# A change to a kernel

A Trainium2 kernel in raw Bass. Each change is traced through the code before it is run; then its result is given, and at the end why.

## The inputs

From the reference program:

~~~python
D_MODEL = 1024
BATCH = 1
SEQ = 2048
DEPTH = 1
GRID_W = 64
CTX_LEN = 256
D_HG = 512
HG_HEADS = 4
HG_DK = D_HG // HG_HEADS
HG_DV = HG_DK
HG_CHUNK = 64
D_RW = D_MODEL - D_HG
RW_HEAD = 64
RW_HEADS = D_RW // RW_HEAD
RW_DECAY_LORA = 32
RW_AAA_LORA = 32
RW_GATE_LORA = 96
HG_COLS = 5 * D_HG
RW_COLS = 3 * D_RW + 2 * RW_DECAY_LORA + RW_AAA_LORA + RW_GATE_LORA
D_IN = HG_COLS + RW_COLS
N_GROUPS = 8
EXPERTS_PER_GROUP = 8
N_EXPERTS = N_GROUPS * EXPERTS_PER_GROUP
TOP_K_INNER = 2
D_EXPERT = 512
MOE_BLOCK = 128
N_MOD = 6
DN_ALPHA = (2.0 * DEPTH) ** 0.25
DN_BETA = (8.0 * DEPTH) ** -0.25
LN_EPS = 1e-5
HEAD_NORM_EPS = 1e-6
RW_GN_EPS = 64e-5
RW_DECAY_SCALE = math.exp(-0.5)
kernel_name = "hybrid_hgrn2_rwkv7_hmoe_dit_block"
~~~

The reference program's inputs, by name, type and shape:

~~~text
x: float32 [1, 2048, 1024]
c: float32 [1, 1024]
ctx: float32 [1, 256, 1024]
c_ctx: float32 [1024]
w_mod: float32 [1, 1024, 6144]
b_mod: float32 [1, 6144]
w_in: float32 [1, 1024, 4288]
w_out: float32 [1, 1024, 1024]
hg_lb_logits: float32 [2, 2, 512]
hg_norm_w: float32 [1, 512]
rw_mu: float32 [1, 1728]
rw_w0: float32 [1, 2, 512]
rw_w_decay2: float32 [1, 2, 32, 512]
rw_a0: float32 [1, 512]
rw_w_a2: float32 [1, 32, 512]
rw_w_g2: float32 [1, 96, 512]
rw_k_k: float32 [1, 512]
rw_k_a: float32 [1, 512]
rw_r_k: float32 [1, 8, 64]
rw_gn_w: float32 [1, 512]
rw_gn_b: float32 [1, 512]
ln1_g: float32 [1, 1024]
ln1_b: float32 [1, 1024]
ln2_g: float32 [1, 1024]
ln2_b: float32 [1, 1024]
moe_w_group: float32 [1, 1024, 8]
moe_b_group: float32 [1, 8]
moe_w_router: float32 [1, 1024, 64]
moe_b_router: float32 [1, 8, 8]
moe_w_gate: float32 [1, 64, 1024, 512]
moe_w_up: float32 [1, 64, 1024, 512]
moe_w_down: float32 [1, 64, 512, 1024]
~~~

## The kernel

This version passes the check below. Parts that the changes do not touch are left out, as marked.

~~~python
import itertools
import math
from contextlib import ExitStack
import concourse.bass as bass
from concourse import mybir
F32 = mybir.dt.float32
I32 = mybir.dt.int32
U32 = mybir.dt.uint32
ALU = mybir.AluOpType
ACT = mybir.ActivationFunctionType
AX = mybir.AxisListType
P = 128
D = 1024
KD = D // P
LAT = 2048
CTX = 256
GRID_W = 64
GROUP = 256
NG = (CTX + LAT) // GROUP
D_HG = 512
HH = 4
D_RW = 512
RH = 8
NPAIR = 4
LORA = 32
GATE_LORA = 96
D_IN = 5 * D_HG + 3 * D_RW + 3 * LORA + GATE_LORA
HG_STEPS = (CTX + LAT) // 128
RW_C = 64
# ... lines 30 to 36 left out
N_TILES = LAT // P
# ... lines 38 to 44 left out
class Order:
    def __init__(self, eng, sem):
        self.eng, self.sem, self.per, self.g, self.k = eng, sem, 0, 0, 0
# ... lines 48 to 50 left out
    def link(self, ins):
        self.count(ins)
        self.eng.wait_ge(self.sem, self.g * self.per + self.k)
    def repeat(self, first, count, body):
# ... lines 55 to 57 left out
        self.per = self.k
        if count > 1:
            with self.eng.Fori(1, count) as g:
                self.g, self.k = g, 0
                body(g)
                assert self.k == self.per
def peel(eng, count, body):
    body(0)
    body(1)
    with eng.Fori(2, count) as g:
# ... lines 68 to 72 left out
    def sb(self, name, shape, dt=F32):
        return self.ctx.enter_context(self.nc.sbuf_tensor(f"{self.stage}_{name}", shape, dt))
# ... lines 75 to 82 left out
class Modulation:
    def __init__(self, nc, m, S, A, K, area):
        self.nc, self.A, self.S, self.K = nc, A, S, K
        self.cols = m.sb("c_cols", [P, 2, KD])
        self.sg = m.sb("c_sig", [P, 2, KD])
        self.cs = m.sb("c_silu", [P, KD, 2])
# ... lines 89 to 95 stand in the diff
        self.lsum = m.sb("lb_sum", [P, 2, HH])
# ... lines 97 to 103 stand in the diff
        self.places = lambda t: t.rearrange("r (b j c) -> j r b c", b=3, j=4)
    def load_c(self, sp):
        A, s = self.A, self.s
        sp.dma_start(self.cols[:, 0, :], A["c"].rearrange("a (k p) -> p (a k)", p=P)).then_inc(s["c_loaded"], 16)
        sp.dma_start(self.cols[:, 1, :], A["c_ctx"].rearrange("(k p) -> p k", p=P)).then_inc(s["c_loaded"], 16)
    def load_w(self, sp, b):
        if b > 0:
            sp.wait_ge(self.s["part_done"], b)
# ... lines 112 to 128 stand in the diff
        sp.dma_start(S["rw_lat"][:, :, GRID_W + LAT:].rearrange("t p w -> p t w"), zv).then_inc(s["pads_stored"], 16)
        sp.dma_start(S["rw_ctx"][:, :, 0:1].rearrange("t p w -> p t w"), zv[:, :, 0:1]).then_inc(s["pads_stored"], 16)
        sp.dma_start(S["rw_ctx"][:, :, CTX + 1:].rearrange("t p w -> p t w"), zv[:, :, 0:1]).then_inc(s["pads_stored"], 16)
        sp.wait_ge(s["spare_rows_set"], 1)
        sp.dma_start(S["row_list"].rearrange("(a p) o -> p a o", p=P), self.spare[:]).then_inc(s["pads_stored"], 16)
    def pool(self, pool):
        nc, K, s = self.nc, self.K, self.s
        nc.gpsimd.memset(K["half"][:], -0.5)
        nc.gpsimd.memset(K["ident"][:], 0.0).then_inc(s["pool_order"], 1)
        pool.wait_ge(s["pool_order"], 1)
# ... lines 139 to 144 stand in the diff
        for c in range(2):
            i = nc.gpsimd.iota(self.spare[:, :, 1 + c], pattern=[[0, LIST_ROWS // P]], base=4 * LAT + c, channel_multiplier=2)
        i.then_inc(s["spare_rows_set"], 1)
    def store(self, pool):
        s = self.s
        pool.wait_ge(s["rows_added"], 8)
        for j in range(4):
            pool.dma_start(self.places(self.S["mod"])[j][:, 1:3], self.row[32 * j:32 * j + 2]).then_inc(s["rows_stored"], 16)
    def act_start(self, act):
# ... lines 154 to 159 stand in the diff
        nc, s = self.nc, self.s
        act.wait_ge(s["part_done"], 1)
        act.wait_ge(s["first_zero"], 1)
        for j in (1, 3):
            q = slice(32 * j, 32 * j + 2)
# ... lines 165 to 178 stand in the diff
        nc.vector.tensor_tensor(K["lb"][:], lexp[:, :, 0, :], self.lsum[:], ALU.mult)
        nc.vector.tensor_tensor(K["omlb"][:], lexp[:, :, 1, :], self.lsum[:], ALU.mult)
    def dve_copy(self, dve):
        nc, s = self.nc, self.s
        dve.wait_ge(s["part_done"], 1)
        dve.wait_ge(s["first_zero"], 1)
        for j in (0, 2):
            q = slice(32 * j, 32 * j + 2)
            nc.vector.tensor_copy(self.first[q, :], self.acc[q, :]).then_inc(s["part_copied"], 1)
# ... lines 188 to 199 stand in the diff
        if b == 1:
            dve.wait_ge(s["row_bias_loaded"], 16 * 8)
        dve.wait_ge(s["part_done"], b + 1)
        for j in range(4):
            q = slice(32 * j, 32 * j + 2)
            nc.vector.tensor_tensor(self.row[q, b - 1, :], self.acc[q, :], self.row[q, b - 1, :], ALU.add).then_inc(s["rows_added"], 1)
    def pe(self, pe, b):
        nc, s = self.nc, self.s
        if b == 0:
            pe.wait_ge(s["silu_done"], 1)
# ... lines 210 to 213 left out
        for k in range(KD):
            if k % 2 == 0:
                pe.wait_ge(self.got[k // 2], 32 * (b + 1))
            for j in range(4):
# ... lines 218 to 226 stand in the diff
def wait(eng, sem, value):
    if not isinstance(value, int) or value > 0:
        eng.wait_ge(sem, value)
def masks(nc, m, K):
# ... lines 231 to 233 left out
    ge, only = m.sb("xor_at_least", [P, 7, RW_C]), m.sb("xor_level", [P, 6, RW_C])
# ... lines 235 to 241 left out
    def on_dve(dve):
        o = Order(dve, vo)
        nc.vector.memset(K["eps"][:], 1e-19).then_inc(act_consts_ready, 1)
        for h in range(2):
            q = slice(h * RW_C, (h + 1) * RW_C)
            nc.vector.tensor_copy(K["idc"][q, :], K["ident"][q, q]).then_inc(act_consts_ready, 1)
# ... lines 248 to 260 left out
        for l in range(6):
            o.link(nc.vector.tensor_scalar(ge[:, l, :], xf[:], float(1 << l), None, ALU.is_ge))
# ... lines 263 to 267 left out
        nc.vector.tensor_copy(K["row"][:], si[:, 0:1])
# ... lines 269 to 284 left out
def level_views(tile, d, level):
    half = 1 << level
    v = tile.rearrange("p h (b m) -> p (h b) m", m=2 * half)
# ... lines 288 to 291 left out
class HgrnScan:
    def __init__(self, nc, m, S, K):
        self.nc, self.S, self.K = nc, S, K
        sb, ps, sem = m.sb, m.ps, m.sem
# ... lines 296 to 316 left out
        s, S = self.s, self.S
# ... lines 318 to 321 left out
    def act(self, act, n, u):
        nc, s, K = self.nc, self.s, self.K
        m, full = n - HG_CTX, with_output(n, HG_CTX)
        for d in range(2):
# ... lines 326 to 328 left out
            nc.scalar.activation(self.lf[d][:], self.qkf[u][d][:, 2], ACT.Ln, bias=K["eps"][:, 0:1]).then_inc(s["logf"], 1)
# ... lines 330 to 410 left out
                    mm = nc.tensor.transpose(self.pst[:, h, :], self.ekb[dd][:, h, :], self.K["ident"][:])
# ... lines 412 to 439 left out
        nc, s, K = self.nc, self.s, self.K
# ... lines 441 to 492 left out
def rw_projection(nc, A, S, K):
    with ExitStack() as ctx:
        m = Mem(nc, ctx, "rwp")
        w_in = m.sb("w_rw", [P, KD, D_IN - 5 * D_HG])
        x = [m.sb(f"x{b}", [P, 2, D]) for b in range(2)]
# ... lines 498 to 500 left out
        hT = [m.sb(f"hT{b}", [P, KD, GROUP]) for b in range(2)]
        cols = m.sb("mod_cols", [P, 2, 2, KD])
        ro = [m.sb(f"rw_out{b}", [P, 14, GROUP]) for b in range(2)]
        tp = [m.ps(f"turned{j}", [P, 512]) for j in range(4)]
        mp = [m.ps(f"product{j}", [P, 512]) for j in range(2)]
        names = ("x_loaded0 x_loaded1 normed rstd_ready stats_ready turned hT_ready_act hT_ready_dve product_done act_freed dve_freed "
                 "rw_stored0 rw_stored1 hT_stored0 hT_stored1 dve_order cols_ready hg_w_loaded")
# ... lines 508 to 510 left out
        mod = Modulation(nc, m, S, A, K, K["w_hg"])
        outs = [(5 * D_HG + j * P, P) for j in range(12)] + [(5 * D_HG + 12 * P, GATE_LORA), (5 * D_HG + 12 * P + GATE_LORA, GATE_LORA)]
        NO = len(outs)
        dead = lambda g, o: isinstance(g, int) and g == 0 and (o < 4 or o == NO - 1)
        with nc.Block() as block:
            @block.sync
            def _(sp):
                def load_x(g, b):
                    if not (isinstance(g, int) and g < 2):
                        sp.wait_ge(s["turned"], 4 * (g - 1))
                    for u in range(2):
                        src = A["ctx"][0, u * P:(u + 1) * P, :] if isinstance(g, int) and g == 0 else A["x"][0, bass.ds((g - 1) * GROUP + u * P, P), :]
# ... lines 523 to 530 stand in the diff
                    for k in range(KD):
# ... lines 532 to 540 stand in the diff
                    sp.dma_start(K["w_hg"][:, k, :], A["w_in"][0, k * P:(k + 1) * P, 0:5 * D_HG]).then_inc(s["hg_w_loaded"], 16)
                with sp.Fori(2, NG // 2) as i:
                    load_x(2 * i + 1, 1)
                    load_x(2 * i + 2, 0)
                sp.wait_ge(s["hg_w_loaded"], 16 * KD)
                sp.wait_ge(mod.s["pads_stored"], 16 * 5)
            @block.gpsimd
            def _(pool):
                def norm(g):
# ... lines 550 to 561 stand in the diff
                    for lo, hi, rows in ((4, 12, P), (12, 13, GATE_LORA)) if ctx_group else ((0, 12, P), (12, 14, GATE_LORA)):
                        dst = S["rw_ctx"] if ctx_group else S["rw_lat"]
                        off = 1 if ctx_group else g * GROUP - GROUP + GRID_W
                        pool.dma_start(dst[lo:hi, 0:rows, bass.ds(off, GROUP)].rearrange("t p c -> p t c"),
# ... lines 566 to 578 stand in the diff
                pool.wait_ge(s["rw_stored1"], 32 * 4)
                pool.wait_ge(mod.s["rows_stored"], 16 * 4)
            @block.scalar
            def _(act):
                def turn(g, b, half, row):
                    act.wait_ge(s["cols_ready"], 1)
                    if not (isinstance(g, int) and g < 2):
                        act.wait_ge(s["product_done"], NO * (g - 1))
                        act.wait_ge(s[f"hT_stored{b}"], 16 * half)
                    for k in range(KD):
                        if k % 4 == 0:
                            act.wait_ge(s["turned"], 4 * g + k // 4 + 1)
                        nc.scalar.activation(hT[b][:, k, 0:P], tp[k // 4][:, (k % 4) * P:(k % 4 + 1) * P], ACT.Identity,
                                             bias=cols[:, row, 0, k:k + 1], scale=cols[:, row, 1, k:k + 1]).then_inc(s["hT_ready_act"], 1)
                def outputs(g, b, half):
                    for o in range(1, NO, 2):
                        act.wait_ge(s["product_done"], NO * g + o + 1)
                        if o == 1 and not (isinstance(g, int) and g < 2):
                            act.wait_ge(s[f"rw_stored{b}"], 32 * half)
                        if dead(g, o):
                            act.sem_inc(s["act_freed"], 1)
                            continue
                        width = outs[o][1]
                        nc.scalar.activation(ro[b][0:width, o, :], mp[1][0:width, 0:GROUP], ACT.Copy).then_inc(s["act_freed"], 1)
# ... lines 603 to 610 stand in the diff
                    turn(2 * i + 1, 1, i, 1)
                    outputs(2 * i, 0, i)
                    turn(2 * i + 2, 0, i + 1, 1)
                    outputs(2 * i + 1, 1, i)
                outputs(NG - 1, 0, NG // 2)
# ... lines 616 to 622 stand in the diff
                    nc.vector.bn_stats(stats[:, 1, 0, :], x[b][:, 1, 0:512])
                    o_.count(nc.vector.bn_stats(stats[:, 1, 1, :], x[b][:, 1, 512:1024]))
                    o_.link(nc.vector.bn_aggr(mv[:, 0, :], stats[:, 0, :, :]))
# ... lines 626 to 631 stand in the diff
                                                ALU.subtract, ALU.mult).then_inc(s["normed"], 1)
                def turn(g, b, half, row):
                    if not (isinstance(g, int) and g < 2):
                        dve.wait_ge(s["product_done"], NO * (g - 1))
                        dve.wait_ge(s[f"hT_stored{b}"], 16 * half)
                    for k in range(KD):
                        if k % 4 == 0:
                            dve.wait_ge(s["turned"], 4 * g + 2 + k // 4 + 1)
# ... lines 640 to 678 stand in the diff
                    for u in range(2):
                        pe.wait_ge(s["normed"], 2 * g + u + 1)
                        if not (isinstance(g, int) and g == 0):
                            pe.wait_ge(s["hT_ready_act"], 8 * g)
                            pe.wait_ge(s["hT_ready_dve"], 8 * g)
                        for k in range(KD):
                            t = nc.tensor.transpose(tp[2 * u + k // 4][:, (k % 4) * P:(k % 4 + 1) * P],
                                                    x[b][:, u, k * P:(k + 1) * P], K["ident"][:])
                            if k % 4 == 3:
                                t.then_inc(s["turned"], 1)
                def products(g, b):
                    pe.wait_ge(s["hT_ready_act"], 8 * g + 8)
                    pe.wait_ge(s["hT_ready_dve"], 8 * g + 8)
                    for o, (c0, width) in enumerate(outs):
                        if dead(g, o):
                            if o < NO - 1:
                                pe.sem_inc(s["product_done"], 1)
                            continue
                        if isinstance(g, int) and g == 0:
                            pe.wait_ge(w_loaded[0 if c0 < blocks[0][1] else 1], 16 * KD)
                        freed, each = (s["dve_freed"], s["act_freed"])[o % 2], 7
                        wait(pe, freed, each * g + o // 2)
                        for k in range(KD):
                            mm = nc.tensor.matmul(mp[o % 2][0:width, 0:GROUP], w_in[:, k, c0 - 5 * D_HG:c0 - 5 * D_HG + width], hT[b][:, k, :],
# ... lines 703 to 713 stand in the diff
                mod.pe(pe, 2)
                with pe.Fori(1, NG // 2) as i:
                    turn(2 * i + 1, 1)
                    products(2 * i, 0)
                    turn(2 * i + 2, 0)
                    products(2 * i + 1, 1)
                products(NG - 1, 0)
# ... lines 721 to 726 left out
class HgProjection:
    def __init__(self, nc, m, S, K):
        self.nc, self.S, self.K = nc, S, K
        self.w, self.hT = K["w_hg"], [m.sb(f"hT{b}", [P, KD, GROUP]) for b in range(2)]
        self.sig, self.sigg = m.sb("sig", [P, 2, 2, GROUP]), m.sb("sig_gate", [P, D_HG])
        self.qo, self.ko, self.fo = (m.sb(f"{x}_out", [P, 2, HH, P]) for x in "qkf")
        self.io, self.go = m.sb("i_out", [P, 2, D_HG]), m.sb("g_out", [P, 2, D_HG])
        self.mp = [m.ps(f"product{j}", [P, 512]) for j in range(4)]
# ... lines 735 to 743 left out
    def stores(self, pool, g, ctx_group):
        S, s = self.S, self.s
# ... lines 746 to 766 left out
        for c in range(2):
            pool.dma_start(S["hg_g"][bass.ds(g * GROUP + c * P, P), :], self.go[:, c, :]).then_inc(s["g_stored"], 16)
    def finish(self, pool):
        for n, per in (("q_stored", 4), ("z_stored", 8), ("i_stored", 4), ("g_stored", 2)):
            pool.wait_ge(self.s[n], 16 * per * NG)
    def act(self, act, g, b):
        nc, s, sig = self.nc, self.s, self.sig
        nth = 0
        for o, (kind, j, _) in enumerate(HG_OUTS):
# ... lines 776 to 786 left out
            if kind == "q":
                nc.scalar.activation(sig[:, nth % 2, 0, :], p[:, 0:GROUP], ACT.Sigmoid).then_inc(s["sig_ready"], 1)
            elif kind == "z":
                nc.scalar.activation(sig[:, nth % 2, 0, :], p[:, 0:GROUP], ACT.Sigmoid, scale=-1.0)
                nc.scalar.activation(sig[:, nth % 2, 1, :], p[:, 0:GROUP], ACT.Sigmoid).then_inc(s["sig_ready"], 3 if j == 7 and unused(g, "g") else 1)
# ... lines 792 to 794 left out
    def dve(self, dve, g, b):
        nc, s, K, sig = self.nc, self.s, self.K, self.sig
# ... lines 797 to 799 left out
        for o, (kind, j, _) in enumerate(HG_OUTS):
# ... lines 801 to 804 left out
            if kind == "q":
# ... lines 806 to 809 left out
                else:
                    nc.vector.tensor_tensor(self.qo[:, :, j, :], by_chunk(p[:, 0:GROUP]), by_chunk(sig[:, nth % 2, 0, :]), ALU.mult).then_inc(s["q_ready"], 1)
# ... lines 812 to 864 left out
N_USES, ACT_USES, DVE_USES = 11, 9, 2
XW = NPAIR * RW_C
HEAD = 2 * XW + NPAIR
ROW = HEAD + 2 * XW
class RwkvPrep:
    def __init__(self, nc, m, A, S, K):
        self.nc, self.A, self.S, self.K = nc, A, S, K
        sb, sem = m.sb, m.sem
# ... lines 873 to 894 left out
        A, s = self.A, self.s
# ... lines 896 to 921 left out
        S, s, turns = self.S, self.s, self.K["turns"]
# ... lines 923 to 948 left out
    def finish(self, sp):
        for n, per in (("g_stored", 1), ("v_stored", 4), ("w_stored0", 2), ("w_stored1", 2), ("tm_stored0", 2), ("tm_stored1", 2), ("b_stored", 1)):
            sp.wait_ge(self.s[n], 16 * per * 2 * NG)
# ... lines 952 to 967 left out
    def act(self, act, q, b):
# ... lines 969 to 1008 left out
        for d in range(2):
# ... lines 1010 to 1012 left out
            for x, src in enumerate((self.bt[d], self.pi[d])):
                row = self.w[d][:, :, HEAD + x * XW:HEAD + (x + 1) * XW].rearrange("p c (j t) -> p j c t", t=RW_C)
# ... lines 1015 to 1023 left out
    def pe(self, pe, q, b):
        nc, s, ps = self.nc, self.s, self.ps
        mix = self.mix[b]
        def emptied(i):
# ... lines 1028 to 1031 left out
            per = {"act": ACT_USES, "dve": DVE_USES}[eng]
            wait(pe, s[eng + "_emptied"], per * qq + sum(1 for x in PREP_USES[:j + 1] if x[2] == eng))
# ... lines 1034 to 1057 left out
            mm = nc.tensor.transpose(ps[1][:, t * P:(t + 1) * P], mix[:, 8 + t, :], self.K["ident"][:])
# ... lines 1059 to 1067 left out
                    mm = nc.tensor.transpose(ps[PREP_USES[use][1]][:, t * P:(t + 1) * P], (self.bt, self.pi)[i][d][:, t, :], self.K["ident"][:])
# ... lines 1069 to 1197 left out
def hg_projection_and_prep(nc, A, S, K):
    with ExitStack() as ctx:
# ... lines 1200 to 1203 left out
        halves = lambda f, eng, g: [shifted(f(eng, 2 * g + j, j), 0.5 * j, 0.5) for j in range(2)]
# ... lines 1205 to 1245 left out
class RwkvScan:
    def __init__(self, nc, m, S, K):
        self.nc, self.S, self.K = nc, S, K
        sb, sem = m.sb, m.sem
        two = lambda f: [[f(u, d) for d in range(2)] for u in range(2)]
        one = lambda name, shape: [sb(f"{name}{d}", shape) for d in range(2)]
        self.row = two(lambda v, d: sb(f"operands{v}{d}", [P, ROW]))
# ... lines 1253 to 1269 left out
    def load_rows(self, sp, m):
        for v in range(2):
            for d in range(2):
                s = self.s[d]
                wait(sp, s["grams"], 4 * m)
                sp.dma_start(self.row[v][d][:], self.S["rw_in"][d, bass.ds(2 * m + v, 1)].rearrange("n p x -> p (n x)")).then_inc(s[f"row_loaded{v}"], 16)
# ... lines 1276 to 1291 left out
    def pe(self, pe, m, u, chain_only=False):
# ... lines 1293 to 1347 left out
        def gram(d, k, v):
# ... lines 1349 to 1356 left out
            row = self.row[v][d]
# ... lines 1358 to 1402 left out
    def act(self, act, m, u, chain_only=False):
# ... lines 1404 to 1418 left out
        def ident(d):
# ... lines 1420 to 1475 left out
    def dve(self, dve, m, u, chain_only=False):
        K, V = self.K, self.nc.vector
# ... lines 1478 to 1505 left out
        def turned(d, l):
# ... lines 1507 to 1542 left out
    def turn(g):
        for u in range(2):
            k = 2 * g + u
            side_by_side(r(eng, k, u), in_gaps(h(eng, k, u)))
# ... lines 1547 to 1555 left out
                def turn(g):
                    for u in range(2):
                        k = 2 * g + u
                        if with_output(k, 1):
                            r.load_chain(sp, k - 1, 0)
                        r.load_rows(sp, k)
                        h.sync(sp, k, u)
                        if with_output(k, 1):
                            r.load_chain(sp, k - 1, 1)
# ... lines 1565 to 1596 left out
class Readout:
    def __init__(self, nc, m, A, S, K):
        self.nc, self.A, self.S, self.K = nc, A, S, K
        sb, sem = m.sb, m.sem
# ... lines 1601 to 1603 left out
        self.half = {n: sb(n, [P, D_HG]) for n in ("hg_w", "gn_w", "gn_b")}
# ... lines 1605 to 1623 left out
        self.es, self.run, self.rk = sb("both", [P, N_EXP]), K["run"], sb("rank_terms", [P, 2, N_EXP])
        self.pt = [m.ps(f"turned{j}", [P, 512]) for j in range(2)]
        self.py = [m.ps(f"projected{j}", [P, 512]) for j in range(2)]
# ... lines 1627 to 1634 left out
    def start_loads(self, sp):
        A, S, s = self.A, self.S, self.s
# ... lines 1637 to 1639 left out
        sp.dma_start(self.rows["g1"][:], S["mod"][0, 2 * D:3 * D].partition_broadcast(P)).then_inc(s["w_loaded"], 16)
# ... lines 1641 to 1653 left out
        S, s = self.S, self.s
# ... lines 1655 to 1672 left out
    def load_x(self, sp, i):
        wait(sp, self.s["residual"], i)
        sp.sem_inc(self.s["turns"], 1)
        sp.dma_start(self.x[:], self.A["x"][0, bass.ds(i * P, P), :]).then_inc(self.s["x_loaded"], 16)
# ... lines 1677 to 1693 left out
    def hg_power(self, pool, i):
# ... lines 1695 to 1698 left out
        G.tensor_tensor(self.hr[:], self.hr[:], self.K["half"][:, 0:HH], ALU.pow).then_inc(s["hg_rstd"], 1)
# ... lines 1700 to 1705 left out
    def rw_power(self, pool, i):
# ... lines 1707 to 1709 left out
        G.tensor_tensor(self.yr[:], self.yr[:], self.K["half"][:, 0:RH], ALU.pow).then_inc(s["rw_rstd"], 1)
# ... lines 1711 to 1720 left out
    def power(self, pool, i, k):
        pool.wait_ge(self.s[f"stat{k + 1}"], i + 1)
        self.nc.gpsimd.tensor_tensor(self.rstd[:, k:k + 1], self.mv[:, k, 1:2], self.K["half"][:, 0:1], ALU.pow).then_inc(self.s[f"rstd{k + 1}"], 1)
# ... lines 1724 to 1726 left out
    def v_scale(self, act, i, u):
        act.wait_ge(self.s[f"loaded{u}"], self.got(i, u))
        for h in range(RH):
            at = (h % 2) * NPAIR + h // 2
# ... lines 1731 to 1745 left out
    def exps(self, act, i):
        nc, s = self.nc, self.s
        act.wait_ge(s["neg_ready"], i + 1)
        nc.scalar.activation(self.ge[:], self.lg[:, 0:N_GRP], ACT.Exp, bias=self.ng[:, 0:1], accum_out=self.gs[:]).then_inc(s["gexp"], 1)
# ... lines 1750 to 1828 left out
        V, s, K, o = self.nc.vector, self.s, self.K, self.oc
# ... lines 1830 to 1864 left out
        V, s, K, o = self.nc.vector, self.s, self.K, self.od
# ... lines 1866 to 1874 left out
    def turn(self, pe, src, banks, dst_sem):
        for k in range(KD):
            t = self.nc.tensor.transpose(banks[k // 4][:, (k % 4) * P:(k % 4 + 1) * P], src[:, k * P:(k + 1) * P], self.K["ident"][:])
        t.then_inc(dst_sem, 1)
# ... lines 1879 to 1931 left out
                def turn(j, u):
                    if tile(j + 2) and not (isinstance(j, int) and j < 0):
                        r.load(sp, j + 2, u)
                    if tile(j):
                        r.load_x(sp, j)
                    if tile(j - 1):
                        r.store(sp, j - 1)
# ... lines 1939 to 1948 left out
                def turn(j, u):
                    if tile(j + 1):
                        r.hg_add(pool, j + 1, 1 - u)
                    if tile(j - 1):
                        r.power(pool, j - 1, 0)
                    if tile(j + 1):
                        r.hg_power(pool, j + 1)
                    if tile(j - 1):
                        r.power(pool, j - 1, 1)
                    if tile(j + 1):
                        r.rw_power(pool, j + 1)
                        r.hg_gate(pool, j + 1, 1 - u)
# ... lines 1961 to 1963 left out
                def turn(j, u):
                    if tile(j):
                        r.mix_copy(act, j)
                    if tile(j - 2):
                        r.h_copy(act, j - 2)
                    if tile(j + 1):
                        r.hg_squares(act, j + 1, 1 - u)
                        r.y_square(act, j + 1)
                        r.v_scale(act, j + 1, 1 - u)
                        r.hg_scale(act, j + 1, 1 - u)
                    if tile(j - 2):
                        r.exps(act, j - 2)
# ... lines 1976 to 1978 left out
                def turn(j, u):
                    if tile(j):
                        r.turn_mix(pe, j)
                    if tile(j - 2):
                        r.turn_h(pe, j - 2)
                    if tile(j - 3):
                        r.pe_ranks(pe, j - 3)
                    if tile(j - 2):
                        r.logits(pe, j - 2)
                    if tile(j):
                        r.project(pe, j)
# ... lines 1990 to 2015 left out
class Dispatch:
    def __init__(self, nc, m, S, K, onehot, picks, picked):
        self.nc, self.S, self.K, self.onehot, self.picks, self.pick_ps = nc, S, K, onehot, picks, picked
# ... lines 2019 to 2023 left out
        per = lambda name, dt=F32: m.sb(name, [P, 2 * N_TILES], dt)
        self.flat, self.b, self.lane, self.bi = per("flat_places"), per("block"), per("lane"), per("block_whole", I32)
        self.n = m.sb("steps_times", [P, LANES + 1])
        self.pos, self.at, self.lane_of, self.posi = (m.sb(n, [P, 2], dt) for n, dt in (("position", F32), ("lane_step", F32), ("position_lane", F32), ("position_whole", I32)))
        self.q, self.ended, self.of, self.differs = m.sb("position_block", [P, 2, 2]), m.sb("ended", [P, 4, N_EXP]), m.sb("block_of", [P, 2, 2]), m.sb("differs", [P, 2])
        self.table = m.sb("block_table", [P, 2, 2])
        self.row = m.sb("token_slots", [P, N_TILES, 2, 3], I32)
# ... lines 2031 to 2036 left out
        K = self.K
# ... lines 2038 to 2047 left out
                i = self.nc.tensor.matmul(self.ps[0:1, x:x + P], self.table[:, c, h:h + 1], self.K["ident"][:], start=True, stop=True)
# ... lines 2049 to 2056 left out
    def dve(self, dve):
        V, K, s = self.nc.vector, self.K, self.s
# ... lines 2059 to 2071 left out
        half = lambda x: (x - 1) / 2.0
# ... lines 2073 to 2077 left out
            o.link(V.tensor_scalar(self.pos[:, h:h + 1], K["row"][:], float(h * P), None, ALU.add))
# ... lines 2079 to 2086 left out
        o.link(V.scalar_tensor_tensor(c[:, 2:3], c[:, 1:2], float(N_EXP), K["row"][0:N_EXP], ALU.mult, ALU.subtract))
# ... lines 2088 to 2138 left out
    def pool(self, pool, gather):
        nc, s = self.nc, self.s
        for j in range(2):
            for c in range(2):
                nc.gpsimd.iota(self.row[:, :, j, 1 + c], pattern=[[4 * P, N_TILES]], base=2 * j + c, channel_multiplier=4)
            nc.gpsimd.iota(self.row[:, :, j, 0], pattern=[[P, N_TILES]], base=0, channel_multiplier=1).then_inc(s["rows_ready"], 1)
        pool.wait_ge(s["rows_ready"], 2)
        pool.wait_ge(s["places_ready"], 1)
        for t in range(N_TILES):
            for j in range(2):
                pool.indirect_dma_start(out=self.S["row_list"], out_offset=bass.IndirectOffsetOnAxis(ap=self.K["place"][:, 2 * t + j:2 * t + j + 1], axis=0),
                                        in_=self.row[:, t, j, :], in_offset=None).then_inc(s["scattered"], 16)
# ... lines 2151 to 2153 left out
def experts(nc, A, S, K):
    KF = D_EXP // P
    H = slice(64, P)
    with ExitStack() as ctx:
# ... lines 2158 to 2160 left out
        both = m.sb("rows_and_rowsT", [P, 2, D])
# ... lines 2162 to 2183 left out
        with nc.Block() as block:
            @block.sync
            def _(sp):
# ... lines 2187 to 2208 left out
                for c in range(2):
                    sp.dma_start(gate[c * 64:(c + 1) * 64], S["mod"][0, 5 * D + c * 512:5 * D + (c + 1) * 512].partition_broadcast(64)).then_inc(s["gate_loaded"], 16)
# ... lines 2211 to 2253 left out
            def _(act):
# ... lines 2255 to 2258 left out
                def turned(g, u):
# ... lines 2260 to 2302 left out
                        t = nc.tensor.transpose(px[j][:, k * P:(k + 1) * P], v[:, 4 * j + k, :], K["ident"][:])
# ... lines 2304 to 2320 left out
                def turn(g, u):
                    pe.wait_ge(s["hid_ready"], 2 * g + u + 1)
                    wait(pe, s["hT_ready"], 2 * g + u)
                    pe.sem_inc(s["turns"], 1)
                    v = hid[u][H].rearrange("t (p k) -> t k p", k=KF)
                    for k in range(KF):
                        i = nc.tensor.transpose(ph[:, k, :], v[:, k, :], K["ident"][H, H])
                    i.then_inc(s["h_turned"], 1)
# ... lines 2329 to 2358 left out
def combine(nc, A, S, K):
    NB = 8
    with ExitStack() as ctx:
# ... lines 2362 to 2382 left out
        with nc.Block() as block:
# ... lines 2384 to 2405 left out
                def turn(i, u):
                    diagonals(i, u)
                    if not (isinstance(i, int) and i < 2):
                        store(i - 2, (u - 2) % NB)
# ... lines 2410 to 2416 left out
            def _(pool):
                def power(i, u):
                    pool.wait_ge(s["stat"], i + 1)
                    nc.gpsimd.tensor_tensor(rstd[:, u:u + 1], mv[:, u, 1:2], K["half"][:, 0:1], ALU.pow).then_inc(s["rstd"], 1)
# ... lines 2421 to 2446 left out
                def turn(i, u):
                    if isinstance(i, int) and i == 0:
                        for t in range(3):
                            weights(t, t)
                    moments(i, u)
                    if isinstance(i, int) and i == 1:
                        dve.wait_ge(s["consts"], 32)
                    if not (isinstance(i, int) and i == 0):
                        affine(i - 1, (u - 1) % NB)
                    weights(i + 3, (u + 3) % NB)
# ... lines 2457 to 2467 left out
                def turn(i, u):
                    pe.wait_ge(loaded[u], got(i, u))
                    pe.wait_ge(s["diagonals"], i + 1)
                    wait(pe, s["total_used"], i - 3)
                    pe.sem_inc(s["turns"], 1)
                    for j in range(2):
                        q = slice(j * 512, (j + 1) * 512)
                        nc.tensor.matmul(total[u % 4][j][:], ai[:], x[u][:, q], start=True, stop=False)
                        nc.tensor.matmul(total[u % 4][j][:], dw[u % 4][:, 0, :], y[u][:, 0, q], start=False, stop=False)
                        k = nc.tensor.matmul(total[u % 4][j][:], dw[u % 4][:, 1, :], y[u][:, 1, q], start=False, stop=True)
                    k.then_inc(s["summed"], 1)
# ... lines 2479 to 2503 left out
    def sb(name, shape, dt=F32):
        return ctx.enter_context(nc.sbuf_tensor(f"const_{name}", shape, dt))
    return {"ident": sb("ident", [P, P]), "ones": sb("ones", [P, P]), "half": sb("minus_half", [P, 32]),
            "lb": sb("lb", [P, 2, HH]), "omlb": sb("one_minus_lb", [P, 2, HH]), "spare": sb("spare", [P, 32])}
def later_constants(nc, ctx):
    def sb(name, shape, dt=F32):
        return ctx.enter_context(nc.sbuf_tensor(f"const_{name}", shape, dt))
# ... lines 2511 to 2513 left out
            "row": sb("row_index", [P, 1]), "block": sb("block_expert_new", [1, 2, 2 * P], I32), "steps": sb("steps", [P, 1], I32)}
def scan_constants(nc, ctx):
    def sb(name, shape, dt=F32):
        return ctx.enter_context(nc.sbuf_tensor(f"const_{name}", shape, dt))
# ... lines 2518 to 2520 left out
def program(nc, A, out, S, stages=None):
    with ExitStack() as ctx, ExitStack() as scan_ctx, ExitStack() as hg_ctx:
        K = constants(nc, ctx)
        K["out"] = out
        with nc.allow_non_contiguous_dma(reason="vectors of a few KB laid out as columns"):
            for f in STAGES[:stages]:
                if f is rw_projection:
                    K["w_hg"] = hg_ctx.enter_context(nc.sbuf_tensor("const_w_hg", [P, KD, 5 * D_HG], F32))
# ... lines 2529 to 2540 left out
def kernel(**inputs):
# ... lines 2542 to 2545 left out
    arrays, A = {}, {}
    for name in INPUTS:
        arrays[f"in_{name}_dram"] = np.ascontiguousarray(inputs[name])
        A[name] = nc.dram_tensor(f"in_{name}_dram", arrays[f"in_{name}_dram"].shape, F32, kind="ExternalInput").ap()
# ... lines 2550 to 2552 left out
~~~

## The check

Each version is built for the chip and then run in the instruction-level simulator with its race detector on. The run must end, and the outputs must be finite and agree with the reference within bounds. A version can fail by a data race, a semaphore race, a deadlock, NaN or inf, wrong values, a read of memory that it has not written, or a refusal by the build. The simulator fills memory that was never written with NaN and refuses most reads of bytes that still belong to an earlier tile. The race detector takes semaphore waits and drains, with what follows from them, as order. Queue order serves between TensorE's matmuls and transposes, except in the row-tile case below; on another engine it does not order a compute instruction's write after an earlier compute instruction's read, whatever the distance. It also counts as data races, when nothing orders them, two engines on one PSUM bank and 32-partition quadrant, reads included; two matmuls from different row tiles of one tiling mode into one bank and quadrant; and two Pool instructions in which different Q7 cores both read or both write the same 16 partitions, the cores being counted from each operand's start partition. A wait on an engine's compute instruction covers its earlier compute instructions. Most reads of SBUF or PSUM bytes last written under another tensor's name are refused, padding included.

## Change 1, to the kernel above

~~~diff
--- before.py
+++ after.py
@@ -89,7 +89,8 @@
         self.w = area[:].rearrange("p k c -> p (k c)")[:, 0:KD * 2 * D].rearrange("p (k c) -> p k c", k=KD)
         self.row = m.sb("mod_row", [P, 2, 512])
         self.first = m.sb("first_row", [P, 512])
-        self.bias = m.sb("mod_bias", [P, 2, 2, KD])
+        self.bias = m.sb("mod_bias", [P, 2, KD])
+        self.brow, self.lrow = m.sb("bias_rows", [2 * KD, P]), m.sb("lb_rows", [4 * HH, P])
         self.lbl = m.sb("lb_logits", [P, 2, 2, HH])
         self.lmax = m.sb("lb_max", [P, 2, HH])
         self.lexp = m.sb("lb_exp", [P, 2, 2, HH])
@@ -97,7 +98,7 @@
         self.zeros = m.sb("zeros", [P, 14 * GRID_W])
         self.spare = m.sb("spare_rows", [P, LIST_ROWS // P, 3], I32)
         self.acc, self.turned = m.ps("mod_acc", [P, 512]), m.ps("mod_turned", [P, 4, P])
-        names = ("c_loaded lb_loaded bias_loaded row_bias_loaded sigmoid_done silu_done lb_max_done lb_exp_done mod_order zeros_set pool_order spare_rows_set "
+        names = ("c_loaded lb_loaded bias_loaded bias_turned lb_turned bias_copied row_bias_loaded sigmoid_done silu_done lb_max_done lb_exp_done mod_order zeros_set pool_order spare_rows_set "
                  "ident_ready first_zero pads_stored rows_stored part_done part_copied part_turned rows_added").split()
         self.s = {n: m.sem(n) for n in names}
         self.got = [m.sem(f"mod_w_loaded{j}") for j in range(4)]
@@ -112,17 +113,16 @@
         for k in range(KD):
             sp.dma_start(self.w[:, k, :], self.A["w_mod"][0, k * P:(k + 1) * P, b * 2 * D:(b + 1) * 2 * D]).then_inc(self.got[k // 2], 16)
     def load_rest(self, sp):
-        A, S, s = self.A, self.S, self.s
-        for r in range(2):
-            sp.dma_start(self.bias[:, r].rearrange("p j k -> p (j k)"), A["b_mod"][0, 0:2 * D].rearrange("(c p) -> p c", p=P)).then_inc(s["bias_loaded"], 16)
-        for d in range(2):
-            for l in range(2):
-                sp.dma_start(self.lbl[:, d, l, :], A["hg_lb_logits"][d, l].rearrange("(h p) -> p h", p=P)).then_inc(s["lb_loaded"], 16)
-    def pads(self, sp):
-        A, S, s = self.A, self.S, self.s
+        A, s = self.A, self.s
+        sp.dma_start(self.brow[:], A["b_mod"][0, 0:2 * D].rearrange("(c p) -> c p", p=P)).then_inc(s["bias_loaded"], 16)
+        sp.dma_start(self.lrow[:], A["hg_lb_logits"].rearrange("d l (h p) -> (d l h) p", p=P)).then_inc(s["lb_loaded"], 16)
+    def load_row_bias(self, sp):
+        A, s = self.A, self.s
         for j in range(4):
             for r in range(2):
                 sp.dma_start(self.row[32 * j + r:32 * j + r + 1], self.places(A["b_mod"])[j][:, 1:3]).then_inc(s["row_bias_loaded"], 16)
+    def pads(self, sp):
+        S, s = self.S, self.s
         sp.wait_ge(s["zeros_set"], 1)
         zv = self.zeros[:].rearrange("p (t w) -> p t w", t=14)
         sp.dma_start(S["rw_lat"][:, :, 0:GRID_W].rearrange("t p w -> p t w"), zv).then_inc(s["pads_stored"], 16)
@@ -139,6 +139,8 @@
         nc.gpsimd.affine_select(out=K["ident"][:], in_=K["ident"][:], compare_op=ALU.not_equal, fill=1.0,
                                 base=0, pattern=[[-1, P]], channel_multiplier=1).then_inc(s["ident_ready"], 1)
         nc.gpsimd.memset(self.first[:], 0.0).then_inc(s["first_zero"], 1)
+    def pool_later(self, pool):
+        nc, K, s = self.nc, self.K, self.s
         nc.gpsimd.memset(self.zeros[:], 0.0).then_inc(s["zeros_set"], 1)
         nc.gpsimd.memset(K["ones"][:], 1.0)
         nc.gpsimd.memset(self.spare[:, :, 0:1], 0)
@@ -154,6 +156,8 @@
         nc, s = self.nc, self.s
         act.wait_ge(s["c_loaded"], 32)
         nc.scalar.activation(self.sg[:], self.cols[:], ACT.Sigmoid).then_inc(s["sigmoid_done"], 1)
+    def act_bounds(self, act):
+        nc, s = self.nc, self.s
         act.wait_ge(s["lb_max_done"], 1)
         nc.scalar.activation(self.lexp[:], self.lbl[:], ACT.Exp).then_inc(s["lb_exp_done"], 1)
     def act_copy(self, act):
@@ -165,14 +169,24 @@
             nc.scalar.activation(self.first[q, :], self.acc[q, :], ACT.Copy).then_inc(s["part_copied"], 1)
     def dve_start(self, dve):
         nc, s, K = self.nc, self.s, self.K
-        o = Order(dve, s["mod_order"])
         dve.wait_ge(s["sigmoid_done"], 1)
         nc.vector.tensor_tensor(self.cs[:].rearrange("p k r -> p r k"), self.cols[:], self.sg[:], ALU.mult).then_inc(s["silu_done"], 1)
-        dve.wait_ge(s["lb_loaded"], 64)
-        lbl, lexp = self.lbl, self.lexp
+    def dve_bias(self, dve):
+        nc, s, at = self.nc, self.s, 2 * KD
+        dve.wait_ge(s["bias_turned"], 1)
+        nc.vector.tensor_copy(self.bias[:].rearrange("p j k -> p (j k)"), self.turned[:, 0, 0:at]).then_inc(s["bias_copied"], 1)
+        dve.wait_ge(s["lb_turned"], 1)
+        nc.vector.tensor_copy(self.lbl[:].rearrange("p d l h -> p (d l h)"), self.turned[:, 0, at:at + 4 * HH]).then_inc(s["bias_copied"], 1)
+    def dve_bounds(self, dve):
+        nc, s = self.nc, self.s
+        self.o = o = Order(dve, s["mod_order"])
+        dve.wait_ge(s["bias_copied"], 2)
+        lbl = self.lbl
         o.link(nc.vector.tensor_tensor(self.lmax[:], lbl[:, :, 0, :], lbl[:, :, 1, :], ALU.max))
         o.link(nc.vector.tensor_tensor(lbl[:, :, 0, :], lbl[:, :, 0, :], self.lmax[:], ALU.subtract))
         nc.vector.tensor_tensor(lbl[:, :, 1, :], lbl[:, :, 1, :], self.lmax[:], ALU.subtract).then_inc(s["lb_max_done"], 1)
+    def dve_bounds_end(self, dve):
+        nc, s, K, o, lexp = self.nc, self.s, self.K, self.o, self.lexp
         dve.wait_ge(s["lb_exp_done"], 1)
         o.link(nc.vector.tensor_tensor(self.lsum[:], lexp[:, :, 0, :], lexp[:, :, 1, :], ALU.add))
         o.link(nc.vector.reciprocal(self.lsum[:], self.lsum[:]))
@@ -188,12 +202,12 @@
     def dve_columns(self, dve, cols, ready):
         nc, s = self.nc, self.s
         dve.wait_ge(s["part_turned"], 1)
-        dve.wait_ge(s["bias_loaded"], 32)
+        dve.wait_ge(s["bias_copied"], 2)
         by_row = self.turned[:].rearrange("p c (b x) -> p x b c", x=32)
         halves = lambda t, r, j: t[:, r, j, :].rearrange("p (b c) -> p b c", b=2)
         for r in range(2):
             for j in range(2):
-                i = nc.vector.scalar_tensor_tensor(halves(cols, r, j), by_row[:, 1 - r, 2 * j:2 * j + 2], float(j), halves(self.bias, r, j), ALU.add, ALU.add)
+                i = nc.vector.scalar_tensor_tensor(halves(cols, r, j), by_row[:, 1 - r, 2 * j:2 * j + 2], float(j), self.bias[:, j].rearrange("p (b c) -> p b c", b=2), ALU.add, ALU.add)
         i.then_inc(ready, 1)
     def dve_rows(self, dve, b):
         nc, s = self.nc, self.s
@@ -218,9 +232,16 @@
                 mm = nc.tensor.matmul(self.acc[32 * j:32 * j + 2, :], self.cs[:, k, :], self.w[:, k, j * 512:(j + 1) * 512],
                                       start=(k == 0), stop=(k == KD - 1))
         mm.then_inc(s["part_done"], 1)
+    def pe_bias(self, pe):
+        nc, s, at = self.nc, self.s, 2 * KD
+        pe.wait_ge(s["bias_loaded"], 16)
+        nc.tensor.transpose(self.turned[:, 0, 0:at], self.brow[:], self.K["ident"][0:at, 0:at]).then_inc(s["bias_turned"], 1)
+        pe.wait_ge(s["lb_loaded"], 16)
+        nc.tensor.transpose(self.turned[:, 0, at:at + 4 * HH], self.lrow[:], self.K["ident"][0:4 * HH, 0:4 * HH]).then_inc(s["lb_turned"], 1)
     def pe_turn(self, pe):
         nc, s = self.nc, self.s
         pe.wait_ge(s["part_copied"], 4)
+        pe.wait_ge(s["bias_copied"], 2)
         for c in range(4):
             t = nc.tensor.transpose(self.turned[:, c, :], self.first[:, c * P:(c + 1) * P], self.K["ident"][:])
         t.then_inc(s["part_turned"], 1)
@@ -523,8 +544,8 @@
                         sp.dma_start(x[b][:, u, :], src).then_inc(s[f"x_loaded{b}"], 16)
                 mod.load_c(sp)
                 load_x(0, 0)
+                mod.load_rest(sp)
                 mod.load_w(sp, 0)
-                mod.load_rest(sp)
                 for b, (lo, hi) in enumerate(blocks):
                     if b == 1:
                         load_x(1, 1)
@@ -532,9 +553,10 @@
                         sp.dma_start(w_in[:, k, lo - 5 * D_HG:hi - 5 * D_HG], A["w_in"][0, k * P:(k + 1) * P, lo:hi]).then_inc(w_loaded[b], 16)
                 load_x(2, 0)
                 mod.load_w(sp, 1)
+                mod.load_row_bias(sp)
+                load_x(3, 1)
+                mod.load_w(sp, 2)
                 mod.pads(sp)
-                mod.load_w(sp, 2)
-                load_x(3, 1)
                 load_x(4, 0)
                 sp.wait_ge(mod.s["part_done"], 3)
                 for k in range(KD):
@@ -550,12 +572,12 @@
                     for u in range(2):
                         pool.wait_ge(s["stats_ready"], 2 * g + u + 1)
                         nc.gpsimd.tensor_tensor(rstd[:, u:u + 1], mv[:, u, 1:2], K["half"][:, 0:1], ALU.pow).then_inc(s["rstd_ready"], 1)
-                def stores(g, b):
+                def stores(g, b, ahead=True):
                     pool.wait_ge(s["hT_ready_act"], 8 * g + 8)
                     pool.wait_ge(s["hT_ready_dve"], 8 * g + 8)
                     pool.dma_start(S["hT"][bass.ds(g, 1)].rearrange("n p k t -> p (n k) t"), hT[b][:]).then_inc(s[f"hT_stored{b}"], 16)
-                    if not (isinstance(g, int) and g == NG - 1):
-                        norm(g + 1)
+                    if ahead:
+                        norm(g + 2)
                     pool.wait_ge(s["act_freed"], 7 * g + 7)
                     pool.wait_ge(s["dve_freed"], 7 * g + 7)
                     ctx_group = isinstance(g, int) and g == 0
@@ -566,13 +588,15 @@
                                        ro[b][0:rows, lo:hi, :]).then_inc(s[f"rw_stored{b}"], 16)
                 mod.pool(pool)
                 norm(0)
+                mod.pool_later(pool)
+                norm(1)
                 stores(0, 0)
                 with pool.Fori(0, NG // 2 - 1) as i:
                     for b in range(2):
                         stores(2 * i + 1 + b, 1 - b)
                 mod.store(pool)
-                stores(NG - 2, 1)
-                stores(NG - 1, 0)
+                stores(NG - 2, 1, False)
+                stores(NG - 1, 0, False)
                 pool.wait_ge(s["hT_stored0"], 16 * 5)
                 pool.wait_ge(s["hT_stored1"], 16 * 4)
                 pool.wait_ge(s["rw_stored0"], 32 * 5)
@@ -603,8 +627,9 @@
                 mod.act_start(act)
                 mod.act_copy(act)
                 turn(0, 0, 0, 0)
+                mod.act_bounds(act)
+                outputs(0, 0, 0)
                 turn(1, 1, 0, 1)
-                outputs(0, 0, 0)
                 turn(2, 0, 1, 1)
                 outputs(1, 1, 0)
                 with act.Fori(1, NG // 2) as i:
@@ -616,7 +641,8 @@
             @block.vector
             def _(dve):
                 o_ = Order(dve, s["dve_order"])
-                def norm(g, b):
+                def norm_stats(g, b):
+                    o_.g, o_.k = g, 0
                     dve.wait_ge(s[f"x_loaded{b}"], 16 * (g - b) + 32)
                     nc.vector.bn_stats(stats[:, 0, 0, :], x[b][:, 0, 0:512])
                     o_.link(nc.vector.bn_stats(stats[:, 0, 1, :], x[b][:, 0, 512:1024]))
@@ -626,6 +652,8 @@
                     nc.vector.tensor_scalar(mv[:, 0, 1:2], mv[:, 0, 1:2], LN_EPS, None, ALU.add).then_inc(s["stats_ready"], 1)
                     o_.link(nc.vector.bn_aggr(mv[:, 1, :], stats[:, 1, :, :]))
                     nc.vector.tensor_scalar(mv[:, 1, 1:2], mv[:, 1, 1:2], LN_EPS, None, ALU.add).then_inc(s["stats_ready"], 1)
+                    o_.per = o_.k
+                def norm_scale(g, b):
                     for u in range(2):
                         dve.wait_ge(s["rstd_ready"], 2 * g + u + 1)
                         nc.vector.tensor_scalar(x[b][:, u, :], x[b][:, u, :], mv[:, u, 0:1], rstd[:, u:u + 1],
@@ -640,39 +668,48 @@
                         nc.vector.tensor_scalar(hT[b][:, k, P:2 * P], tp[2 + k // 4][:, (k % 4) * P:(k % 4 + 1) * P],
                                                 cols[:, row, 1, k:k + 1], cols[:, row, 0, k:k + 1],
                                                 ALU.mult, ALU.add).then_inc(s["hT_ready_dve"], 1)
-                def outputs(g, b, half):
+                def outputs(g, b, half, ahead=True):
                     for o in range(0, NO, 2):
                         dve.wait_ge(s["product_done"], NO * g + o + 1)
                         if o == 0 and not (isinstance(g, int) and g < 2):
                             dve.wait_ge(s[f"rw_stored{b}"], 32 * half)
                         if dead(g, o):
                             dve.sem_inc(s["dve_freed"], 1)
-                            continue
-                        width = outs[o][1]
-                        nc.vector.tensor_copy(ro[b][0:width, o, :], mp[0][0:width, 0:GROUP]).then_inc(s["dve_freed"], 1)
-                def ahead(g, b, half, row):
-                    o_.g, o_.k = g, 0
-                    norm(g, b)
-                    o_.per = o_.k
-                    if isinstance(g, int) and g == 0:
-                        mod.dve_copy(dve)
-                        mod.dve_columns(dve, cols, s["cols_ready"])
-                        dve.wait_ge(s["cols_ready"], 1)
-                    turn(g, b, half, row)
+                        else:
+                            width = outs[o][1]
+                            nc.vector.tensor_copy(ro[b][0:width, o, :], mp[0][0:width, 0:GROUP]).then_inc(s["dve_freed"], 1)
+                        if ahead and o == 6:
+                            norm_stats(g + 2, b)
+                        if ahead and o == 8:
+                            norm_scale(g + 2, b)
                 mod.dve_start(dve)
-                ahead(0, 0, 0, 0)
-                ahead(1, 1, 0, 1)
+                norm_stats(0, 0)
+                norm_scale(0, 0)
+                mod.dve_bias(dve)
+                mod.dve_copy(dve)
+                mod.dve_columns(dve, cols, s["cols_ready"])
+                dve.wait_ge(s["cols_ready"], 1)
+                turn(0, 0, 0, 0)
+                norm_stats(1, 1)
+                norm_scale(1, 1)
+                mod.dve_bounds(dve)
                 outputs(0, 0, 0)
+                turn(1, 1, 0, 1)
                 mod.dve_rows(dve, 1)
-                ahead(2, 0, 1, 1)
+                turn(2, 0, 1, 1)
                 outputs(1, 1, 0)
                 mod.dve_rows(dve, 2)
-                with dve.Fori(1, NG // 2) as i:
-                    ahead(2 * i + 1, 1, i, 1)
+                mod.dve_bounds_end(dve)
+                with dve.Fori(1, NG // 2 - 1) as i:
+                    turn(2 * i + 1, 1, i, 1)
                     outputs(2 * i, 0, i)
-                    ahead(2 * i + 2, 0, i + 1, 1)
+                    turn(2 * i + 2, 0, i + 1, 1)
                     outputs(2 * i + 1, 1, i)
-                outputs(NG - 1, 0, NG // 2)
+                turn(NG - 2, 1, NG // 2 - 1, 1)
+                outputs(NG - 3, 0, NG // 2 - 1)
+                turn(NG - 1, 0, NG // 2, 1)
+                outputs(NG - 2, 1, NG // 2 - 1, False)
+                outputs(NG - 1, 0, NG // 2, False)
             @block.tensor
             def _(pe):
                 def turn(g, b):
@@ -703,11 +740,12 @@
                                                   start=(k == 0), stop=(k == KD - 1))
                         mm.then_inc(s["product_done"], 2 if dead(g, o + 1) else 1)
                 pe.wait_ge(mod.s["ident_ready"], 1)
+                mod.pe_bias(pe)
                 turn(0, 0)
                 mod.pe(pe, 0)
                 mod.pe_turn(pe)
+                products(0, 0)
                 turn(1, 1)
-                products(0, 0)
                 mod.pe(pe, 1)
                 turn(2, 0)
                 products(1, 1)
~~~

### Trace

1. The hunks, in the diff's order.
- The `bias` tile shrinks to `[P, 2, KD]`, and `brow` [16, 128] and `lrow` [16, 128] are new.
- Semaphores `bias_turned`, `lb_turned` and `bias_copied` are new.
- `load_rest` loads rows. `load_row_bias` is split from `pads`.
- `pool` is split into `pool` and `pool_later`, and `act_start` into `act_start` and `act_bounds`.
- `dve_start` is split into four parts. The new `dve_bias` copies `turned[:, 0, 0:16]` and `turned[:, 0, 16:32]`.
- `dve_columns` waits on `bias_copied` and reads the smaller `bias`.
- `pe_bias` is new: two transposes into `turned[:, 0]`. `pe_turn` waits on `bias_copied`.
- Sync issue order changes: `load_rest` earlier; row bias, x(3), w(2), pads later.
- Pool `stores` runs `norm(g + 2)`; ACT swaps `outputs(0)` and `turn(1)`.
- DVE `norm` splits into `norm_stats` and `norm_scale`, run from `outputs` at o = 6 and o = 8; the last trips are unrolled.
- PE runs `pe_bias` first, and `products(0, 0)` before `turn(1, 1)`.

2. Row loads. `b_mod[0, 0:2*D]` as `(c p) -> c p` gives 2048/128 = 16 rows, which fits `[2 * KD, P]`. `hg_lb_logits` as `(d l h) p` gives 2*2*4 = 16 rows, which fits `[4 * HH, P]`. Each is one DMA on its own semaphore, so `wait_ge(..., 16)` means the full count. After transposition column c = j*8 + k, matching `p j k -> p (j k)`; the lb columns are in d, l, h order, matching `p d l h -> p (d l h)`. The shapes agree.

3. Operands of `pe_bias`. The stationary and identity operands start at partition 0 with 16 rows, both fp32, and the output is fp32 [128, 16]. `ident` is awaited just before by `pe.wait_ge(mod.s["ident_ready"], 1)`. Both transposes sit in the same row tile, so PE against PE is ordered by its queue. These operands are legal.

4. Does anything separate the second transpose from the first DVE copy? `turned` is `[P, 4, P]` fp32, that is 4*128*4 = 2048 bytes, exactly one bank. PE runs: transpose into columns 0:16, then `.then_inc(s["bias_turned"], 1)`; then `pe.wait_ge(s["lb_loaded"], 16)`; then transpose into columns 16:32, `.then_inc(s["lb_turned"], 1)`.
DVE runs: `dve.wait_ge(s["bias_turned"], 1)`; `tensor_copy` reading `turned[:, 0, 0:16]` with inc `bias_copied`; then `dve.wait_ge(s["lb_turned"], 1)`; the second copy.
The first copy needs only the first transpose. The second transpose needs only `lb_loaded`, which a sync DMA raises with no dependency on DVE. Both touch all 128 partitions, so all four quadrants of this bank.

5. Could an earlier wait on DVE order them after all? Before `dve_bias`, DVE has waited on `sigmoid_done`, `x_loaded0`, its own `dve_order`, and `rstd_ready`. These come from ACT, DMA, DVE itself and Pool. ACT's sigmoid waits on `c_loaded`; Pool's power waits on `stats_ready`. None descends from `lb_turned` or from the second transpose. In the other direction, PE reaches `pe.wait_ge(s["bias_copied"], 2)` only in `pe_turn`, after `pe_bias`. So the pair is ordered neither way: a TensorE write and a VectorE read, one bank, same quadrants, disjoint columns.
The Trainium skill's PSUM page states that a collision is per bank and quadrant, not per address, and that disjoint columns still collide. The check counts it as a data race. Timing probably puts both transposes before DVE's late copy, since norm work precedes it, but between these two engines the detector takes only waits and drains, with what follows from them, as order, so slack does not close it. This stands as a finding.

6. The other side of that bank: the second copy against `pe_turn`. `pe_turn` waits on `bias_copied` >= 2, and both copies increment it, so the transposes of `first` follow both reads. `dve_columns` waits on `part_turned`. That part is closed.

7. Deadlock trace at the start. Sync issues c, x(0), rows, w(0), the first weight block, x(1), the second block, then x(2), which waits for `turned` >= 4, from PE `turn(0)`. PE `turn(0)` needs `normed` 2, from `norm_scale(0)`, which precedes `dve_bias`. PE `pe_bias` needs only loads. `mod.pe(0)` needs silu, from `dve_start`. `products(0)` needs hT from both engines, then freed counts from `outputs(0)` on ACT and DVE. DVE reaches it after `norm_stats(1)`, `norm_scale(1)` and `dve_bounds`; `rstd_ready` for group 1 comes from Pool `norm(1)` ahead of `stores(0)`. ACT's `act_bounds` needs `lb_max_done`, from `dve_bounds`. There is no cycle.

8. Does the look-ahead stall? In `outputs(0)` at o = 6, `norm_stats(2, 0)` waits `x_loaded0` >= 16*2 + 32 = 64; x(2) needs only `turned` 4, already given. At o = 8, `norm_scale(2)` needs `rstd_ready` 6, from `norm(2)` inside `stores(0)`, which waits for hT ready 8 and then for `stats_ready` 6, given by `norm_stats(2, 0)` at o = 6. In a middle trip `outputs(2i)` handles group 2i + 2, whose load waits `turned` 4(2i + 1), and PE runs `turn(2i + 1)` before `products(2i)`. On the last trips NG = 9: the loop runs i = 1..3 and covers stats up to group 8 through `outputs(6)` after the loop; `outputs(7)` and `outputs(8)` pass False. Pool's `stores(0)` through `stores(6)` run `norm(2)` through `norm(8)`. The counts match.

9. Reuse of `mv` and `rstd`: `norm_stats(g + 2)` comes after `norm_scale(g + 1)` on DVE, which had waited for Pool's powers of g + 1, so Pool's reads of `mv` are done. Pool rewrites `rstd` after `stats_ready` of g + 2, whose increment covers DVE's earlier reads. For rows, `row_bias_loaded` 128 still gates `dve_rows(1)`, and x(3), waiting for `turned` 8, is met by `turn(1)` after `products(0)`. These hold.

10. Weighing. One fault was found: the second transpose of `pe_bias` against the first copy of `dve_bias` in the bank of `turned`. It is unordered on every schedule and met in the opening instructions. No hang or uninitialised read turned up elsewhere. The forecast is that the race detector will report a PSUM bank race between TensorE and VectorE.

Verdict before the run: it fails with a data race (chance of passing: 7 in 100).

### Result

The version failed with a data race.

~~~text
PsumBankConflict: PSUM bank conflict (core 0): DVE READ(rwp_mod_turned) and the earlier PE WRITE(rwp_mod_turned) both use PSUM bank 7, partitions 0-31, and nothing orders them: the earlier instruction is PE instruction #2 and engine DVE is only synchronized with PE instructions through #1.
Prior Instruction I-980 :  PE Matmult wait:S[rwp_lb_loaded]>=16 out=[dt.float32@rwp_mod_turned_set+16:[[512, 128], [1, 16]]] in=[dt.float32@const_ident_set:[[128, 16], [1, 16]], dt.float32@rwp_lb_rows_set:[[128, 16], [1, 128]]] start_tensor_calc=True stop_tensor_calc=True is_transpose=True tile_size=(32, 128) tile_position=(0, 0)  update:S[rwp_lb_turned]++1
Current Instruction I-564 : DVE TensorCopy wait:S[rwp_bias_turned]>=1 out=[dt.float32@rwp_mod_bias_set:[[16, 128], [1, 16]]] in=[dt.float32@rwp_mod_turned_set:[[512, 128], [1, 16]]]  update:S[rwp_bias_copied]++1
~~~

## Trying a fix

Steps 4 and 5 found this: I-980, the second transpose, awaits only `rwp_lb_loaded`, while copy I-564 awaits only `rwp_bias_turned`; both use bank 7, and DVE knows PE through #1, not #2. The repair must put `lb_turned` before the first copy; `dve_bias` can, keeping both row loads.

~~~diff
--- before.py
+++ after.py
@@ -175,6 +175,6 @@
         nc, s, at = self.nc, self.s, 2 * KD
         dve.wait_ge(s["bias_turned"], 1)
+        dve.wait_ge(s["lb_turned"], 1)
         nc.vector.tensor_copy(self.bias[:].rearrange("p j k -> p (j k)"), self.turned[:, 0, 0:at]).then_inc(s["bias_copied"], 1)
-        dve.wait_ge(s["lb_turned"], 1)
         nc.vector.tensor_copy(self.lbl[:].rearrange("p d l h -> p (d l h)"), self.turned[:, 0, at:at + 4 * HH]).then_inc(s["bias_copied"], 1)
     def dve_bounds(self, dve):
~~~

Both transposes now finish before either DVE read, and `pe_turn` still waits for both copies, so the bank has no unordered pair. The moved wait cannot deadlock: `lb_turned` needs only the identity and the two row loads, which need nothing from DVE. No count or tile size changes. The remaining risk is a fault hidden later in the reordered normalisation or in left-out lines; the counts in steps 7 to 9 make that unlikely. Chance of passing: 88 in 100.

The patched version passed the check.

The run confirms that the bank conflict is gone and that the start still ends; the patched version was not run on a chip. The patch cures the fault and keeps both row loads. It gives up one overlap: the bias copy can no longer run beside the load and transpose of the lower-bound logits. The `bias_turned` wait is now implied by the one on `lb_turned`. The try's "must" is too strong: `pe_bias` could instead have made the second transpose wait for `bias_copied` >= 1, which orders the same pair the other way. No other printed place needs mending.

## Why change 1 failed

The check's rule and the Trainium skill's PSUM page both count by bank and quadrant, not by address, so a wait for the columns being read is not enough.

Before the change no DVE read of this bank was unordered with a PE write to it: DMAs wrote `bias` and `lbl` directly, and the read in `dve_columns` waited for `part_turned`.

A chip would be harmed if the accesses overlap: the PSUM page measured TensorE writes against VectorE reads raising `PSUM_COLLISION` with wrong read data.

The trace in hindsight. The forecast was right. Steps 4 and 5 decided it, and both hold.

Step 8 has a false count: "the loop runs i = 1..3". The DVE loop is `dve.Fori(1, NG // 2 - 1)` with NG = 9, so i is 1 and 2, which covers `outputs(2)` to `outputs(5)`; `outputs(6)` follows, so stats still reach group 8. Step 1's "row bias, x(3), w(2), pads later" holds only for the stores of `pads`: the row bias keeps its place after `mod.load_w(sp, 1)`, and x(3) and w(2) are now issued before `pads`.

The patched version, which only moves one wait in `dve_bias`, bears out in the simulator what steps 7 to 9 conclude: no hang and no race in the reordered parts. The trace named no second fault, and the run showed none.

To carry over. When several transposes fill different columns of one PSUM bank and another engine drains it piece by piece, check that each read is ordered against every one of those writes to the same bank and quadrant, not only against the write of the columns it reads. Either order serves: the read waits for the write, or the write waits for the read.
